# A change to a kernel

A Trainium2 kernel in raw Bass. Each change is traced through the code before it is run; then its result is given, and at the end why.

## The inputs

From the reference program:

~~~python
D_MODEL = 1024
BATCH = 1
SEQ = 256
DEPTH = 1
HEAD_DIM = 64
NSA_HEADS = 8
NSA_KV = 2
SWA_HEADS = 8
SWA_KV = 1
CMP_STRIDE = 16
CMP_LEN = 2 * CMP_STRIDE
CMP_HIDDEN = 256
SEL_LEN = 64
SEL_TOPN = 16
SEL_LOCAL = 2
NSA_WINDOW = 512
SWA_WINDOW = 128
Q_BLOCK = 128
D_FF = 2816
ROPE_THETA = 10000.0
RMS_EPS = 1e-6
FFN_HALF = 0.5
NEG_INF = -1e30
FORCE = 1e9
NSA_Q_W = NSA_HEADS * HEAD_DIM
NSA_KV_W = NSA_KV * HEAD_DIM
NSA_GATE_W = 3 * NSA_HEADS
SWA_Q_W = SWA_HEADS * HEAD_DIM
SWA_KV_W = SWA_KV * HEAD_DIM
IN_WIDTHS = (NSA_Q_W, NSA_KV_W, NSA_KV_W, NSA_KV_W, NSA_KV_W, NSA_KV_W, NSA_KV_W, NSA_GATE_W,
             SWA_Q_W, SWA_KV_W, SWA_KV_W, D_MODEL, D_MODEL)
DEPTH_2 = 2
MLA_HEADS = 8
MLA_NOPE = 64
MLA_ROPE = 32
MLA_V = 64
MLA_Q_RANK = 768
MLA_KV_RANK = 256
DSA_HEADS = 4
DSA_DIM = 64
IDX_HEADS = 8
IDX_DIM = 32
DSA_TOPK_MAX = 256
RET_HEADS = 4
RET_DK = 64
RET_DV = 64
RET_CHUNK = 128
D_FF_2 = 4 * D_MODEL
EPS = 1e-6
SPLITS = MLA_COLS + DSA_COLS + RET_COLS
def setup_inputs(seed=0):
    out = dict(first_inputs(seed))
    for name, value in second_inputs(seed + 1).items():
        if name != "x":
            out[name + "_2"] = value
    return out
def setup_inputs(seed=0):
    import zlib
    import numpy as np
    out = dict(_drawn_inputs(seed))
    spreads = {}
    factors = {'norm_ffn1': 3.27,
     'norm_mix': 4.522,
     'cmp_pe_k': 6.981,
     'swa_sinks': 3.746,
     'norm_ffn2': 3.803,
     'g_q_2': 6.716,
     'g_kv_2': 3.404,
     'g_ret_2': 2.904}
    for name, (base, spread) in spreads.items():
        noise = np.random.default_rng([zlib.crc32(name.encode()), seed]).standard_normal(out[name].shape)
        drawn = base * np.exp(spread * noise) if base else spread * noise
        out[name] = jnp.asarray(drawn.astype(out[name].dtype))
    for name, factor in factors.items():
        out[name] = (out[name] * factor).astype(out[name].dtype)
    return out
~~~

## The kernel

This version passes the check below. Parts that the changes do not touch are left out, as marked.

~~~python
import numpy as np
import concourse.bass as bass
from concourse import mybir
from contextlib import ExitStack
P = 128
T = 256
NT = T // P
D = 1024
KD = D // P
HD = 64
RING = 3
BODY = 6
# ... lines 13 to 16 left out
NCMP = T // 16 - 1
# ... lines 18 to 53 left out
    def perm(half, first=0):
# ... lines 55 to 68 left out
        return (np.arange(T, dtype=np.float32)[None, :] * inv(half)[rows % half][:, None]).astype(np.float64)
# ... lines 70 to 90 left out
             for g in gamma]
    put("decay", np.concatenate(decay, 1))
    return c1, c2
# ... lines 94 to 104 stand in the diff
    S += [("wout", 0, n) for n in range(4)]
    S += [("split", 2), ("stat", 2), ("ffn1", 1), ("norm", 3)]
    for l in (1, 2):
        n = 2 + 2 * l
        S += [("split", n), ("proj", l, "qi"), ("stat", n), ("proj", l, "cq0"), ("rtok", n), ("proj", l, "cq1"),
# ... lines 110 to 130 left out
def attention(l, tiles, fill, after, every):
    jobs = [(a, t, g) for a, t in tiles for g in range(len(groups(a, t)))]
    last = {(a, t): len(groups(a, t)) - 1 for a, t in tiles}
    fill = list(fill)
    S = [("s", l) + j for j in jobs[:2]]
    for n, job in enumerate(jobs):
# ... lines 137 to 142 left out
        if n:
            S.append(("pv", l) + jobs[n - 1])
            if jobs[n - 1][2] == last[jobs[n - 1][:2]]:
                S.append(("o", l) + jobs[n - 1][:2])
        if fill and n % every == 1:
            S.append(fill[0])
            S += after.get(fill.pop(0), [])
    S += [("pv", l) + jobs[-1], ("o", l) + jobs[-1][:2]]
# ... lines 151 to 158 stand in the diff
        "rk": [(1992, 256)], "rq": [(1736, 256)], "rv": [(2248, 256)], "rg": [(2504, 256)],
        "cq0": [(0, 256)], "cq1": [(256, 256)], "cq2": [(512, 256)], "ckv": [(768, 256)]}
def pieces(l, name):
    return PROJ[(0, name)] if l == 0 else PROJ[name]
NORM_GAIN = [("norm_ffn1", 0), ("norm_mix", 0), ("norm_ffn2", 0), ("norm_final", 0), ("g_mix_2", 0), ("g_mlp_2", 0),
             ("g_mix_2", 8), ("g_mlp_2", 8), ("g_final_2", 0)]
def two_blocks(nc, A, const1, const2, out):
# ... lines 166 to 169 left out
    with ctx:
        def sb(name, shape, dt=f32):
            return ctx.enter_context(nc.sbuf_tensor(name, shape, dt))
# ... lines 173 to 178 left out
        work = sb("work", [P, KD, T])
# ... lines 180 to 189 left out
        xs = sb("xs", [P, 2, 512])
# ... lines 191 to 193 left out
        negm, dsink, esink = sb("negm", [P, 3, 8]), sb("dsink", [P, 2, 8]), sb("esink", [P, 2, 8])
        rsum, coef, rinv8 = sb("rsum", [P, 8, 2, 8]), sb("coef", [P, 8]), sb("rinv8", [P, 8])
        gates = sb("gates", [P, NT, 24])
        rstd = sb("rstd", [P, 3, T])
        rtok = sb("rtok", [P, 3, NT])
        m8, cneg, gn = sb("m8", [P, 8]), sb("cneg", [P, 2, 8]), sb("gn", [P, 4, 8])
        cmp_w2k, cmp_w2v = sb("cmp_w2k", [P, 2, 2, HD]), sb("cmp_w2v", [P, 2, HD])
        bias1 = sb("bias1", [P, 2])
        gkT = sb("gkT", [P, 2, 2, CP])
        gvT = sb("gvT", [P, 2, 2, 4, CP])
        kcR = sb("kcR", [P, 2, CP])
        xpe_hi, xpe_lo = hid_hi[:, 0:2, 0:480], hid_lo[:, 0:2, 0:480]
        scr = sb("scr", [P, 9728])
        def region(at, *shape):
# ... lines 208 to 214 left out
        sig_gate = region(0, 16, T)
# ... lines 216 to 220 left out
        vsl, vwn, svt = region(6912, 2, P), region(7168, 2, P), region(7424, 2, HD)
# ... lines 222 to 227 left out
        vm = region(6144, 2, 512)
        avt, wit = region(7168, 2, HD), region(7296, 2, 8)
        krR = region(7312, 1, T)
# ... lines 231 to 236 stand in the diff
        wflat = work[:, :, :].rearrange("p a b -> p (a b)")
        x2 = wflat[:, 0:1024].rearrange("p (v g t) -> p v g t", v=2, g=2)[:, :, :, :]
        xpe = wflat[:, 1024:1024 + 480]
        vblk = wflat[:, 1536:2048]
        xin = wflat.rearrange("p (t f) -> p t f", t=NT)
# ... lines 242 to 257 left out
        bank = [ctx.enter_context(nc.psum_tensor(f"bank{i}", [P, 512], f32)) for i in range(8)]
        acc = bank[0:4]
        raw_ready = [sem(f"raw_ready{i}") for i in range(RING)]
        hi_ready, lo_ready = sem("hi_ready"), sem("lo_ready")
        slab_done = sem("slab_done")
# ... lines 263 to 270 left out
        sq_ready, sq_sum, pool_step = sem("sq_ready"), sem("sq_sum"), sem("pool_step")
# ... lines 272 to 288 left out
        slabs, SL = [], {}
# ... lines 290 to 301 left out
        def job(key, b=None, freed_by=None, of_slab=False):
            if b is None:
                b = 4 + _next[0] % 4
                _next[0] += 1
            if of_slab:
                READY[key] = (slab_done, len(slabs))
            else:
                _use[b] += 1
                READY[key] = (bank_ready[b], _use[b])
            JOB[key] = (b, _free[b])
            if b in LASTFREE:
                SPECIAL[key] = LASTFREE.pop(b)
            if freed_by is None:
                _free[b] += 1
            else:
                LASTFREE[b] = freed_by
        XSC, RO, BUFUSE = {}, {}, {}
# ... lines 319 to 321 left out
        HN = {}
# ... lines 323 to 333 left out
        for st in STEPS:
# ... lines 335 to 376 left out
            elif kind == "proj":
# ... lines 378 to 380 left out
                if name == "misc":
                    if l:
# ... lines 383 to 385 left out
                        XSC[(l, "kr")] = (st, 2)
                    else:
                        bring(st, [(0, "sk")], 2)
# ... lines 389 to 395 stand in the diff
                elif name in ("qi", "aq", "rk", "rq"):
                    bring(st, [(l, name)], {"qi": 1, "aq": 0, "rk": 1, "rq": 0}[name])
# ... lines 398 to 402 left out
            elif kind == "ukv":
                slab(st)
                for n in range(6):
                    job(st + (n,), of_slab=(n == 5))
            elif kind == "rope":
                RO[st[1:]] = len(RO)
                job(st)
            elif kind == "cmp1":
# ... lines 411 to 416 stand in the diff
                    bring(st, [(0, "kc")], 2)
            elif kind == "gate":
                slab(st)
                job(st, of_slab=True)
# ... lines 421 to 477 left out
        def take(pe, key):
            b, frees = JOB[key]
            if frees:
                pe.wait_ge(bank_free[b], frees)
            if key in SPECIAL:
                pe.wait_ge(BYNAME[SPECIAL[key][0]], SPECIAL[key][1])
            return bank[b]
        def filled(key):
            return READY[key][0]
        def await_bank(eng, key):
            eng.wait_ge(*READY[key])
            return bank[JOB[key][0]]
        def freed(key):
            return bank_free[JOB[key][0]]
        def free_count(key):
            b, frees = JOB[key]
            return bank_free[b], frees + 1
# ... lines 495 to 503 left out
        def halves(ap):
            return ap.rearrange("p (a t) -> p a t", a=2)
        def split_jobs(st):
            if st[0] == "ot":
# ... lines 508 to 514 stand in the diff
                c64 = (cos_p[:, :], sin_p[:, :])
            pick = {"sk": (src, 1, P, "perm64", c64, skT), "kc": (src, 1, P, "perm64", c64, kcR), "k": (src, 2, P, "perm64", c64, kT),
                    "nq0": (src, 2, P, "perm64", c64, nqT[:, 0:2]), "nq1": (src, 2, P, "perm64", c64, nqT[:, 2:4]),
                    "sq0": (src, 2, P, "perm64", c64, sqT[:, 0:2]), "sq1": (src, 2, P, "perm64", c64, sqT[:, 2:4]),
# ... lines 519 to 525 left out
            a, n, rows, perm, tabs, dst = pick[name]
# ... lines 527 to 554 left out
        def load_slab(sp, s):
# ... lines 556 to 559 left out
            if kind == "proj":
# ... lines 561 to 563 left out
                dst = raw[:, slot, 0:KD * width].rearrange("p (k c) -> p k c", k=KD)
# ... lines 565 to 589 left out
            dst = raw[:, slot, 0:k * src.shape[2]].rearrange("p (k c) -> p k c", k=k)
# ... lines 591 to 605 left out
        def _(sp):
# ... lines 607 to 609 left out
            def body(first, it, kinds):
                for j in range(BODY):
# ... lines 612 to 617 left out
                    dst = raw[:, n % RING, :].rearrange("p (k c) -> p k c", k=src.shape[1])
# ... lines 619 to 646 left out
        def _(pool):
# ... lines 648 to 651 left out
            nc.gpsimd.memset(gkT[:, :, :, :], 0.0).then_inc(pool_setup, 1)
            nc.gpsimd.memset(gvT[:, :, :, :, :], 0.0).then_inc(pool_setup, 1)
            nc.gpsimd.memset(kcR[:, :, :], 0.0).then_inc(pool_setup, 1)
            nc.gpsimd.memset(rsum[:, :, :, :], 0.0).then_inc(pool_setup, 1)
            stepped = [0]
# ... lines 657 to 664 stand in the diff
                        stepped[0] += 1
                        pool.wait_ge(pool_step, stepped[0])
                    else:
                        ins.then_inc(sq_sum, 1)
# ... lines 669 to 676 stand in the diff
                        if l == 0:
                            pool.wait_ge(trig, 2)
                            scaled(l, "64", (cos_p[:, :], sin_p[:, :]), rstd[:, 0, :])
# ... lines 680 to 684 left out
                if st[0] == "rank":
                    for name in ("cq0", "cq1", "cq2", "ckv"):
                        pool.wait_ge(*free_count(("proj", st[1], name)))
# ... lines 688 to 690 left out
                if st[0] == "rope":
                    r = RO[st[1:]]
                    src, n, nrow, _, (cos, _), dst = rotation(*st[1:])
                    pool.wait_ge(*free_count(XSC[st[1:]][0]))
# ... lines 695 to 712 left out
        def _(act):
# ... lines 714 to 727 left out
            for l in range(2):
                act.dma_start(gret[:, l, :], A["g_ret_2"][l:l + 1, :].to_broadcast([P, T])).then_inc(small_in, 16)
# ... lines 730 to 733 left out
            def split(s, it=0, free=True):
                act.wait_ge(raw_ready[s % RING], RAWC[s] + 16 * (BODY // RING) * it)
                if free:
                    act.wait_ge(slab_done, s - SPLIT + 1 + BODY * it)
                n = width(s)
                nc.scalar.activation(w_hi[:, s % SPLIT, 0:n], raw[:, s % RING, 0:n], ACT.Copy).then_inc(hi_ready, 1)
            def ahead(s):
                while nxt[0] <= min(s + 2, NSLAB - 1):
                    split(nxt[0], free=nxt[0] >= SPLIT)
                    nxt[0] += 1
# ... lines 744 to 747 left out
            def hidden(st, i, buf, it=0):
                act.wait_ge(hid_ready, FF[st][0] + i + 1 + 2 * it)
                nc.scalar.activation(hid_hi[:, buf, :], hid[:, buf, :], ACT.Copy).then_inc(hidh_ready, 1)
            def squares(st, i, buf, it=0):
                b, frees = JOB[("f", st[1], i)]
# ... lines 753 to 759 stand in the diff
                if kind == "split":
                    n = st[1]
                    g0 = GROW[NORM_GAIN[n][0]] + NORM_GAIN[n][1]
                    act.wait_ge(*free_count(("gains", 0 if n == 0 else 1)))
                    for b in range(4):
# ... lines 765 to 772 stand in the diff
                        act.wait_ge(h_ready, HN[n] + b + 1)
                        nc.scalar.activation(sq[:, 2 * b:2 * b + 2, :], hT[:, 2 * b:2 * b + 2, :], ACT.Square).then_inc(sq_ready, 1)
                    pb = await_bank(act, st)
                    nc.scalar.activation(rstd[:, 0, :], pb[:, 0:T], ACT.Sqrt, bias=bias1[:, 0:1], scale=1.0 / D).then_inc(freed(st), 1)
                elif kind == "stat":
                    pb = await_bank(act, st)
                    nc.scalar.activation(rstd[:, 0, :], pb[:, 0:T], ACT.Sqrt, bias=bias1[:, 0:1], scale=1.0 / D).then_inc(freed(st), 1)
                    if st[1] == 0:
                        act.wait_ge(setup, 5)
                        nc.scalar.activation(sin_p[:, :], red, ACT.Sin).then_inc(trig, 1)
                        nc.scalar.activation(cos_p[:, :], ang, ACT.Sin, bias=bias1[:, 1:2], scale=-1.0).then_inc(trig, 1)
                elif kind == "rtok":
                    pb = await_bank(act, st)
                    if st[1] > 0:
                        nc.scalar.activation(rtok[:, 0, :], pb[:, 0:T:P], ACT.Copy)
                        nc.scalar.activation(rtok[:, 1, :], pb[:, 0:T:P], ACT.Copy, scale=1.0 / 16).then_inc(freed(st), 1)
                    else:
                        nc.scalar.activation(rtok[:, 2, :], pb[:, 0:T:P], ACT.Copy).then_inc(freed(st), 1)
                elif kind == "ffn1":
# ... lines 792 to 801 left out
                    first, bodies = 1, (FF1 - 1) // body
                    if s0 < RING:
                        turn(first, 0)
                        first, bodies = first + body, bodies - 1
# ... lines 806 to 821 left out
                elif kind == "proj":
# ... lines 823 to 828 left out
                    pb = await_bank(act, st)
                    if name == "misc" and l == 0:
                        for r in range(0, P, 64):
                            nc.scalar.activation(xs1[r:r + 64, 0, :], pb[0:64, 0:T], ACT.Copy)
                        tok = pb[:, T:T + 176].rearrange("p (t c) -> p t c", t=NT)
                        act.wait_ge(*free_count(("rtok", 1)))
                        for t in range(NT):
                            r = rtok[:, 0, t:t + 1]
# ... lines 837 to 848 stand in the diff
                            nc.scalar.activation(xs[r:r + 64, 0, 0:T], pb[0:64, 0:T], ACT.Copy)
                        for r in range(0, P, 32):
                            nc.scalar.activation(xs[r:r + 32, 0, T:2 * T], pb[64:96, 0:T], ACT.Copy)
                        for r in BEFORE[st + ("b",)]:
                            act.wait_ge(rope_done, RO[r] + 1)
                        nc.scalar.activation(xs1[0:MLA_Q, 0, :], pb[0:MLA_Q, T:2 * T], ACT.Copy).then_inc(freed(st), 1)
                        tok_job = st + ("b",)
                        tok = await_bank(act, tok_job)[:, 0:144].rearrange("p (t c) -> p t c", t=NT)
                        act.wait_ge(*free_count(("rtok", 2 + 2 * l)))
                        for t in range(NT):
                            nc.scalar.activation(avt[:, t, :], tok[:, t, 0:HD], ACT.Copy, scale=rtok[:, 0, t:t + 1])
                            last = nc.scalar.activation(wit[:, t, :], tok[:, t, HD:HD + 8], ACT.Copy, scale=rtok[:, 1, t:t + 1])
                        last.then_inc(freed(tok_job), 1)
                    elif name in ("rv", "rg"):
                        for t in range(NT):
                            last = nc.scalar.activation((rvt if name == "rv" else rgt)[:, t, :], pb[:, t * T:t * T + T],
                                                        ACT.Copy if name == "rv" else ACT.Silu, scale=rtok[:, 0, t:t + 1])
                        last.then_inc(freed(st), 1)
                    elif name in ("cq0", "cq1", "cq2", "ckv"):
                        if name == "cq0":
                            act.wait_ge(sq_sum, SS[("stat", 2 + 2 * l)] + 1)
                            act.wait_ge(r_ready, RN[("stat", 2 + 2 * l)] + 1)
                        k = 2 * ("cq0", "cq1", "cq2", "ckv").index(name)
                        nc.scalar.activation(sq[:, k:k + 2, :], halves(pb[:, :]), ACT.Square)
                        for i in range(2):
# ... lines 874 to 880 stand in the diff
                    _, l, n = st
                    ahead(SL[st])
                    for r in BEFORE[st]:
                        act.wait_ge(rope_done, RO[r] + 1)
                    pb = await_bank(act, st)
                    buf = XSC[(l, f"uq{n}")][1]
                    nc.scalar.activation(xs[0:MLA_Q, buf, :], pb[0:MLA_Q, :], ACT.Copy, scale=MLA_Q ** -0.5).then_inc(freed(st), 1)
                elif kind == "ukv":
                    ahead(SL[st])
                    act.wait_ge(*free_count(("rtok", -st[1])))
                    for t in range(NT):
                        pb = await_bank(act, st + (4 + t,))
                        nc.scalar.activation(vm[:, t, :], pb[:, :], ACT.Copy, scale=rtok[:, 2, t:t + 1]).then_inc(freed(st + (4 + t,)), 1)
                elif kind == "cmp1":
                    v = "kv".index(st[1])
                    act.wait_ge(xpe_ready, v + 1)
                    nc.scalar.activation(xpe_hi[:, v, :], xpe, ACT.Copy).then_inc(xpeh_ready, 1)
# ... lines 898 to 911 stand in the diff
                        act.wait_ge(rope_done, RO[r] + 1)
                    pb = await_bank(act, st)
                    nc.scalar.activation(xs1[:, 0, 0:32], pb[:, 0:32], ACT.Copy).then_inc(freed(st), 1)
                elif kind == "gate":
                    n = st[1]
                    ahead(SL[st])
                    act.wait_ge(*free_count(st))
                    nc.scalar.activation(sig_gate[:, 2 * n:2 * n + 2, :], sig_gate[:, 2 * n:2 * n + 2, :], ACT.Sigmoid).then_inc(sig_ready, 1)
                elif kind == "s":
# ... lines 921 to 923 left out
                    buf = q % 3
                    act.wait_ge(negm_ready, q + 1)
                    if q >= 3:
                        await_bank(act, ("t",) + ATTLIST[q - 3])
# ... lines 928 to 933 left out
                    for i, h in enumerate(heads):
                        c = slice(i * nk, i * nk + nk)
                        last = nc.scalar.activation(probs[:, buf, c], pb[:, c], ACT.Exp, bias=negm[:, buf, i:i + 1],
# ... lines 937 to 942 left out
                elif kind == "rank":
                    act.wait_ge(rank_mean, st[1])
                    for n, dim in enumerate((768, 256)):
                        last = nc.scalar.activation(rstd[:, 1 + n, :], rstd[:, 1 + n, :], ACT.Sqrt, bias=bias1[:, 0:1], scale=1.0 / dim)
# ... lines 947 to 963 left out
        def _(dve):
# ... lines 965 to 980 left out
            def ahead(s):
                while nxt[0] <= min(s + 2, NSLAB - 1):
                    split(nxt[0])
                    nxt[0] += 1
# ... lines 985 to 1018 left out
            def gated(st, i, buf, it=0):
# ... lines 1020 to 1022 left out
                V.tensor_tensor(hid[:, buf, :], silu_sb, hid[:, buf, :], ALU.mult).then_inc(hid_ready, 1)
            def relu(st, i, it=0):
                b, frees = JOB[("f", st[1], i)]
                dve.wait_ge(slab_done, SL[("f", st[1], i)] + 1 + BODY * it)
                V.scalar_tensor_tensor(halves(silu_sb), halves(bank[b][:, :]), 0.0, r2(), ALU.max, ALU.mult).then_inc(bank_free[b], 1)
            def rest(n, buf, turn):
                dve.wait_ge(hidh_ready, n + 1 + turn)
                V.tensor_tensor(hid_lo[:, buf, :], hid[:, buf, :], hid_hi[:, buf, :].bitcast(f32), ALU.subtract).then_inc(hidl_ready, 1)
            def prepare():
# ... lines 1032 to 1034 left out
                V.tensor_copy(identb[:, :], con("ident")).then_inc(setup, 1)
# ... lines 1036 to 1042 left out
                link(V.scalar_tensor_tensor(red, turns, -TWO_PI_1, ang, ALU.mult, ALU.add))
                link(V.scalar_tensor_tensor(red, turns, -TWO_PI_2, red, ALU.mult, ALU.add))
                link(V.scalar_tensor_tensor(red, turns, -TWO_PI_3, red, ALU.mult, ALU.add))
# ... lines 1046 to 1052 stand in the diff
                return V.tensor_tensor(dst.rearrange("p (h d) -> p h d", h=n), src.rearrange("p (h d) -> p h d", h=n),
                                       bc(c, n, HD), ALU.mult)
            for st in STEPS:
                kind = st[0]
                if kind == "gains":
                    pb = await_bank(dve, st)
                    c = slice(0, KD) if st[1] == 0 else slice(KD, NGAIN)
                    V.tensor_copy(gains[:, c], pb[:, c]).then_inc(freed(st), 1)
                elif kind == "split":
                    n = st[1]
                    g0 = GROW[NORM_GAIN[n][0]] + NORM_GAIN[n][1]
                    for b in range(5):
                        if b < 4:
                            up_to_date(n, b)
                        for k in (2 * b - 2, 2 * b - 1) if b else ():
# ... lines 1068 to 1073 stand in the diff
                    if st[1] == 0:
                        prepare()
                elif kind == "norm":
                    for b in range(4):
                        up_to_date(st[1], b)
                    dve.wait_ge(*free_count(st))
# ... lines 1080 to 1085 left out
                elif kind == "ffn1":
                    s0 = SL[("g", st[1], 0)]
                    with dve.Fori(0, (FF1 - 1) // 2) as it:
                        for i in (1, 2):
                            s = SL[("g", st[1], i)]
                            buf = (i - 1) % 2
# ... lines 1092 to 1114 left out
                elif kind in ("proj", "uq"):
                    ahead(SL[st])
                    if kind == "proj" and st[2] == "kcvc":
                        pb = await_bank(dve, st)
                        for v in range(2):
                            for g in range(2):
                                rows_, t0 = slice(64 * g, 64 * g + 64), v * T
                                V.tensor_tensor(x2[0:64, v, g, :], pb[rows_, t0:t0 + T], rstd[rows_, 0, :], ALU.mult)
                                last = V.tensor_tensor(x2[64:128, v, g, 0:T - 1], pb[rows_, t0 + 1:t0 + T], rstd[rows_, 0, 1:T], ALU.mult)
                        last.then_inc(freed(st), 1)
                    if kind == "proj" and st in OT:
# ... lines 1126 to 1128 left out
                        for i in range(2):
                            last = V.scalar_tensor_tensor(on_lo[:, k + i, :], pb[:, i * T:i * T + T], rank_gain(st[1], k + i),
# ... lines 1131 to 1142 left out
                elif kind == "rope":
# ... lines 1144 to 1147 left out
                    if st[2] == "kc":
                        view = [x[:, 0:32].rearrange("p (g c) -> p g c", g=2)[:, :, 0:NCMP] for x in (turn_s, pb, turn_c[:, r % 2])]
                        s_ = sin[:, 31:T:16].unsqueeze(1).to_broadcast([P, 2, NCMP])
                        dst = kcR[:, :, 0:NCMP]
# ... lines 1152 to 1160 left out
                elif kind == "cmp1":
# ... lines 1162 to 1168 left out
                    for g in range(2):
                        for a in range(2):
                            src = x2[:, v, g, 16 * a:16 * a + 240].rearrange("p (c b e) -> p b c e", b=8, e=2)[:, :, :, 0]
                            last = V.tensor_tensor(out_v[:, a, :, g, :], src, bc(gains[:, pe0 + 8 * a:pe0 + 8 * a + 8], 8, NCMP), ALU.add)
# ... lines 1173 to 1181 left out
                elif kind == "s":
# ... lines 1183 to 1185 left out
                    nh, buf = len(heads), q % 3
# ... lines 1187 to 1248 left out
                elif kind == "idx":
# ... lines 1250 to 1260 left out
                    part = score[:, t, 256:256 + nk]
                    link(V.tensor_reduce(part, rw.rearrange("p h k -> p k h"), AX.X, ALU.add))
                    turn_used[0] = None
                    first = heads[0] == 0
                    causal = con("causal")[:, 256 - nk:256]
                    link(V.tensor_tensor(score[:, t, 0:nk], part, causal if first else score[:, t, 0:nk], ALU.add))
                elif kind == "topk":
# ... lines 1268 to 1273 left out
                    if r1 == TOP_ROUNDS:
                        part = score[:, t, 256:256 + nk]
                        link(V.tensor_scalar(part, sc, 0.75 * TAKEN, NEG, ALU.is_gt, ALU.mult))
                        V.tensor_tensor(selb[:, t, 0:nk], part, con("causal")[:, 256 - nk:256], ALU.add).then_inc(sel_ready, 1)
                elif kind == "rank":
                    pb = await_bank(dve, st)
                    part = rstd[:, 1:3, :]
# ... lines 1281 to 1295 left out
                elif kind == "retv":
# ... lines 1297 to 1314 left out
                    dve.wait_ge(*free_count(("proj", l, "rg")))
                    V.tensor_tensor(mix[:, :, 768:1024], tok, rgt[:, :, :], ALU.mult).then_inc(oc_ready, 1)
                    turn_used[0] = (oc_ready, NT + l)
                elif kind in ("ot", "mixt"):
                    for key, k0, t in split_jobs(st):
# ... lines 1320 to 1322 left out
                        hi, lo = (n_hi, n_lo) if kind == "ot" else (on_hi, on_lo)
                        V.tensor_tensor(lo[:, k0:k0 + 4, c], pb[:, :].rearrange("p (k c) -> p k c", k=4),
                                        hi[:, k0:k0 + 4, c].bitcast(f32), ALU.subtract).then_inc(freed(key), 1)
                elif kind == "branch":
                    ahead(SL[("wb", 1)])
# ... lines 1328 to 1336 stand in the diff
                            dve.wait_ge(*free_count(("wb", b)))
                            V.tensor_tensor(part, part, halves(o_tmp[:, :]), ALU.add).then_inc(merged, 1)
                            turn_used[0] = (merged, b + 1)
                        if b:
                            k = slice(2 * b - 2, 2 * b)
                            dve.wait_ge(ot_hi, OT[st] + b)
                            V.tensor_tensor(on_lo[:, k, :], work[:, k, :], on_hi[:, k, :].bitcast(f32), ALU.subtract).then_inc(ot_lo, 1)
                elif kind == "y":
                    _, t, h = st
                    pb = await_bank(dve, st)
                    V.tensor_copy(yout[:, t, 512 * h:512 * h + 512], pb[:, :]).then_inc(y_ready, 1)
        @block.tensor
        def _(pe):
            MM = nc.tensor.matmul
            fresh = [None]
            def group(out, K, stat, mov, first=True, last=True):
                for k in range(K):
                    if fresh[0] is not None:
                        pe.wait_ge(*fresh[0](k))
                    for n, (a, b) in enumerate(((0, 0), (0, 1), (1, 0))):
                        mm = MM(out, stat(k, a), mov(k, b), start=(first and k == 0 and n == 0),
                                stop=(last and k == K - 1 and n == 2), skip_group_check=True)
                if K == KD:
                    fresh[0] = None
                return mm
# ... lines 1362 to 1368 left out
            def w(s, lo):
                return (wl if lo else wh)(s)
# ... lines 1371 to 1374 left out
            def features(out, s, wide, c0, n, K=KD, k0=0, xn=xn):
                return group(out, K, lambda k, lo: w(s, lo)[:, k * wide + c0:k * wide + c0 + n], lambda k, lo: xn(k0 + k, lo))
            def tokens(out, s, wide, c0, n, t):
                return group(out, KD, lambda k, lo: xn(k, lo)[:, t * P:t * P + P],
                             lambda k, lo: w(s, lo)[:, k * wide + c0:k * wide + c0 + n])
# ... lines 1380 to 1406 left out
            def stat(st):
# ... lines 1408 to 1412 left out
            ident = con("ident")
            for st in STEPS:
# ... lines 1415 to 1476 left out
                elif kind == "proj":
                    _, l, name = st
                    s = SL[st]
                    weights(s)
                    pb = take(pe, st)
                    if name == "misc" and l == 0:
# ... lines 1483 to 1492 stand in the diff
                        st = st + ("b",)
# ... lines 1494 to 1500 stand in the diff
                        mm = pair(pb, s)
                    mm.then_inc(filled(st), 1)
                elif kind == "uq":
                    if st[2] == 0:
                        for name in ("cq0", "cq1", "cq2", "ckv"):
                            pe.wait_ge(*free_count(("proj", st[1], name)))
# ... lines 1507 to 1511 left out
                    mm.then_inc(filled(st), 1)
                elif kind == "ukv":
                    s = SL[st]
                    weights(s)
                    for n in range(4):
# ... lines 1517 to 1519 left out
                        mm.then_inc(filled(st + (n,)), 1)
                    for t in range(NT):
# ... lines 1522 to 1524 left out
                        mm.then_inc(filled(st + (4 + t,)), 1)
                elif kind == "rope":
                    src, n, nrow, perm, _, _ = rotation(*st[1:])
                    pe.wait_ge(*free_count(XSC[st[1:]][0]))
# ... lines 1529 to 1533 left out
                    mm.then_inc(filled(st), 1)
                elif kind == "cmp1":
                    v = "kv".index(st[1])
                    pb = take(pe, st)
                    pe.wait_ge(xpel_ready, v + 1)
                    for half in range(2):
# ... lines 1540 to 1553 stand in the diff
                            mm = MM(pb[:, 0:32], cmp_w2k[:, m, :, :].rearrange("p a d -> p (a d)"), gkT[:, m, :, :],
                                    start=(m == 0), stop=(m == 1))
                        else:
                            mm = MM(pb[:, 0:HD], gvT[:, m, :, :, :].rearrange("p g h c -> p (g h c)"), cmp_w2v[:, m, :],
                                    start=(m == 0), stop=(m == 1))
                    mm.then_inc(filled(st), 1)
                elif kind == "gate":
                    s = SL[st]
                    weights(s)
                    pair(take(pe, st), s).then_inc(filled(st), 1)
                elif kind == "s":
# ... lines 1565 to 1567 left out
                    if g == 0:
                        need = {"slc": ("k", "nq1"), "win": ("k", "nq1"), "swa": ("sk", "sq1"), "dsa": ("ak", "aq"), "mla": ("uq3",)}[a]
                        pe.wait_ge(rope_done, max(RO[(l, u)] for u in need) + 1)
                        if a == "mla":
                            pe.wait_ge(kr_done, l)
                            pe.wait_ge(*free_count(("ukv", l, 3)))
# ... lines 1574 to 1583 left out
                    mm.then_inc(filled(st), 1)
                elif kind == "t":
                    q = ATT[st[1:]]
                    pe.wait_ge(*free_count(("s",) + st[1:]))
                    pb = take(pe, st)
                    for c in range(4):
                        mm = nc.tensor.transpose(pb[:, c * P:c * P + P], probs[:, q % 3, c * P:c * P + P], ident)
                    mm.then_inc(filled(st), 1)
                elif kind == "pv":
# ... lines 1593 to 1599 stand in the diff
                            pe.wait_ge(o_free, o - 3)
                    pe.wait_ge(*free_count(("t",) + st[1:]))
                    for i, h in enumerate(heads):
# ... lines 1603 to 1607 left out
                elif kind == "cs":
                    t = st[1]
                    pe.wait_ge(rope_done, RO[(0, "kc")] + 1)
# ... lines 1611 to 1618 left out
                    mm.then_inc(filled(st), 1)
# ... lines 1620 to 1645 left out
                elif kind == "ret":
# ... lines 1647 to 1650 left out
                    blk, first, n_q = (0, 0, T) if n < 2 else (1, P, P)
# ... lines 1652 to 1744 left out
~~~

## The check

Each version is built for the chip and then run in the instruction-level simulator with its race detector on. The run must end, and the outputs must be finite and agree with the reference within bounds. A version can fail by a data race, a semaphore race, a deadlock, NaN or inf, wrong values, a read of memory that it has not written, or a refusal by the build. The simulator fills memory that was never written with NaN and refuses most reads of bytes that still belong to an earlier tile.

## Change 1, to the kernel above

~~~diff
--- before.py
+++ after.py
@@ -94,11 +94,12 @@
 def schedule():
     S = [("gains", 0)] + [("x", b) for b in range(4)]
     S += [("split", 0), ("stat", 0), ("ffn1", 0), ("gains", 1), ("split", 1)]
-    S += [("proj", 0, "nq0"), ("stat", 1), ("proj", 0, "kcvc"), ("rtok", 1), ("proj", 0, "misc"), ("proj", 0, "ksl"),
-          ("rope", 0, "nq0"), ("proj", 0, "kwn"), ("rope", 0, "sk"), ("proj", 0, "sq0"), ("rope", 0, "k"),
+    S += [("proj", 0, "nq0"), ("stat", 1), ("proj", 0, "kcvc"), ("rtok", 1), ("proj", 0, "misc"), ("proj", 0, "kk"),
+          ("rope", 0, "nq0"), ("proj", 0, "vv"), ("rope", 0, "sk"), ("proj", 0, "sq0"), ("rope", 0, "k"),
           ("proj", 0, "nq1"), ("rope", 0, "sq0"), ("proj", 0, "sq1"), ("rope", 0, "nq1"), ("rope", 0, "sq1")]
     fill = [("cmp1", "k"), ("cmp1", "v")] + [("gate", n) for n in range(8)]
-    after = {("cmp1", "k"): [("cmp2", "k")], ("cmp1", "v"): [("cmp2", "v"), ("rope", 0, "kc")]}
+    after = {("cmp1", "v"): [("cmpt", "k")], ("gate", 0): [("cmp2", "k"), ("cmpt", "v")],
+             ("gate", 1): [("cmp2", "v"), ("rope", 0, "kc")]}
     S += attention(0, [("slc", 0), ("slc", 1), ("win", 0), ("win", 1), ("swa", 0), ("swa", 1)], fill, after, 2)
     S += [("cs", 0), ("cs", 1), ("ct", 0), ("ct", 1), ("o", 0, "cmp", 0), ("o", 0, "cmp", 1)]
     S += [("ot", "a", 0), ("ot", "a", 1), ("ot", "b", 0), ("ot", "b", 1), ("branch",)]
@@ -151,8 +152,8 @@
     for f in fill:
         S += [f] + after.get(f, [])
     return S
-PROJ = {(0, "kcvc"): [(512, 256)], (0, "misc"): [(1816, 128), (1280, 24)], (0, "ksl"): [(768, 256)],
-        (0, "kwn"): [(1024, 256)], (0, "nq0"): [(0, 64), (256, 64), (64, 64), (320, 64)],
+PROJ = {(0, "kcvc"): [(512, 256)], (0, "misc"): [(1816, 128), (1280, 24)], (0, "kk"): [(768, 128), (1024, 128)],
+        (0, "vv"): [(896, 128), (1152, 128)], (0, "nq0"): [(0, 64), (256, 64), (64, 64), (320, 64)],
         (0, "nq1"): [(128, 64), (384, 64), (192, 64), (448, 64)],
         (0, "sq0"): [(1304, 256)], (0, "sq1"): [(1560, 256)],
         "misc": [(1312, 64), (1696, 32), (1376, 64), (1728, 8), (1024, 32)], "qi": [(1440, 256)], "aq": [(1056, 256)],
@@ -231,6 +232,7 @@
         mix = region(7568, 2, D)
         rvt = sb("rvt", [P, 2, T])
         rgt = sb("rgt", [P, 2, T])
+        cmp_h = rgt[0:2 * NCMP, :, :]
         o_tmp = turn_s
         selb = sb("selb", [P, NT, T], bf16)
         score = probsT
@@ -389,7 +391,7 @@
                 elif name in ("cq0", "cq1", "cq2", "ckv"):
                     OT[st] = ohi[0]
                     ohi[0] += 1
-                elif name == "kwn":
+                elif name == "kk":
                     bring(st, [(0, "k")], 0)
                 elif name in ("nq0", "nq1", "sq0", "sq1"):
                     bring(st, [(0, name)], {"nq0": 1, "nq1": 0, "sq0": 1, "sq1": 1}[name])
@@ -411,6 +413,8 @@
                 slab(st + (0,))
                 slab(st + (1,))
                 job(st, of_slab=True)
+            elif kind == "cmpt":
+                job(st)
             elif kind == "cmp2":
                 job(st)
                 if st[1] == "k":
@@ -508,7 +512,7 @@
                 return [(st, 0 if st[1] == "a" else 4, st[2])]
             return [(st + (b,), 4 * b, st[2]) for b in range(2)]
         def rotation(l, name):
-            buf = XSC[(l, name)][1]
+            buf = XSC[(l, "k" if name == "kk" else name)][1]
             src = xs1 if buf == 2 else xs[:, buf, :].rearrange("p (a t) -> p a t", a=2)
             c64, c32, c96 = tab[l]["64"], tab[l].get("32"), tab[l].get("96")
             if name == "kc":
@@ -657,8 +661,10 @@
             def scaled(l, name, table, r):
                 for dst, src in zip(tab[l][name], table):
                     nc.gpsimd.tensor_tensor(dst, src, r, ALU.mult).then_inc(tab_ready, 1)
-            def add_up(parts):
+            def add_up(parts, quarters=None):
                 for n, (a, b) in enumerate(parts):
+                    if quarters is not None and n < 3:
+                        pool.wait_ge(sq_ready, quarters + n + 2)
                     ins = nc.gpsimd.tensor_tensor(sq[:, a, :], sq[:, a, :], sq[:, b, :], ALU.add)
                     if n < len(parts) - 1:
                         ins.then_inc(pool_step, 1)
@@ -669,8 +675,7 @@
             for st in STEPS:
                 if st[0] == "stat":
                     n = st[1]
-                    pool.wait_ge(sq_ready, HN[n] + 4)
-                    add_up([(slice(0, 4), slice(4, 8)), (slice(0, 2), slice(2, 4)), (0, 1)])
+                    add_up([(slice(0, 2), slice(2, 4)), (slice(0, 2), slice(4, 6)), (slice(0, 2), slice(6, 8)), (0, 1)], HN[n])
                     if n in (1, 4, 6):
                         l = n // 2 - 1 if n > 1 else 0
                         pool.wait_ge(r_ready, RN[st] + 1)
@@ -753,7 +758,6 @@
                 act.wait_ge(bank_free[b], frees + 1 + it)
                 nc.scalar.activation(hid[:, buf, :], silu_sb, ACT.Square)
                 nc.scalar.activation(hid_hi[:, buf, :], silu_sb, ACT.Square).then_inc(hidh_ready, 1)
-            ahead(-1)
             act.wait_ge(pool_setup, 8)
             for st in STEPS:
                 kind = st[0]
@@ -765,8 +769,9 @@
                         act.wait_ge(h_ready, HN[n] + b + 1)
                         for k in (2 * b, 2 * b + 1):
                             nc.scalar.activation(n_hi[:, k, :], hT[:, k, :], ACT.Copy, scale=gains[:, g0 + k:g0 + k + 1]).then_inc(norm_h, 1)
-                    for b in range(4):
                         nc.scalar.activation(sq[:, 2 * b:2 * b + 2, :], hT[:, 2 * b:2 * b + 2, :], ACT.Square).then_inc(sq_ready, 1)
+                    if n == 0:
+                        ahead(-1)
                 elif kind == "norm":
                     n = st[1]
                     for b in range(4):
@@ -837,12 +842,11 @@
                             nc.scalar.activation(svt[:, t, :], tok[:, t, 0:HD], ACT.Copy, scale=r)
                             last = nc.scalar.activation(gates[:, t, :], tok[:, t, HD:HD + 24], ACT.Sigmoid, scale=r)
                         last.then_inc(freed(st), 1)
-                    elif name in ("ksl", "kwn"):
-                        half = 0 if name == "ksl" else T
-                        nc.scalar.activation(xs[:, 0, half:half + T], pb[:, 0:T], ACT.Copy)
+                    elif name == "vv":
                         for t in range(NT):
-                            last = nc.scalar.activation((vsl if name == "ksl" else vwn)[:, t, :], pb[:, T + t * P:T + t * P + P], ACT.Copy,
-                                                        scale=rtok[:, 0, t:t + 1])
+                            for i, dst in enumerate((vsl, vwn)):
+                                c = t * T + i * P
+                                last = nc.scalar.activation(dst[:, t, :], pb[:, c:c + P], ACT.Copy, scale=rtok[:, 0, t:t + 1])
                         last.then_inc(freed(st), 1)
                     elif name == "misc":
                         for r in range(0, P, 64):
@@ -874,7 +878,7 @@
                             last = nc.scalar.activation(on_hi[:, k + i, :], pb[:, i * T:i * T + T], ACT.Copy, scale=rank_gain(l, k + i))
                         last.then_inc(ot_hi, 1)
                     else:
-                        buf = XSC[(l, name)][1]
+                        buf = XSC[(l, "k" if name == "kk" else name)][1]
                         scale = 0.125 if name in ("nq0", "nq1", "sq0", "sq1", "aq", "rk") else 1.0
                         nc.scalar.activation(xs[:, buf, :], pb[:, :], ACT.Copy, scale=scale).then_inc(freed(st), 1)
                 elif kind == "uq":
@@ -898,14 +902,15 @@
                     ahead(SL[st + (0,)])
                     ahead(SL[st + (1,)])
                     pb = await_bank(act, st)
-                    src = pb[:, 0:60].rearrange("p (m c) -> p m c", m=2)
+                    nc.scalar.activation(cmp_h[:, v, :], pb[0:2 * NCMP, 0:T], ACT.Gelu_apprx_tanh).then_inc(freed(st), 1)
+                elif kind == "cmpt":
+                    pb = await_bank(act, st)
                     for m in range(2):
-                        tile = src[:, m, :].rearrange("p (g c) -> p g c", g=2)
-                        if v == 0:
-                            last = nc.scalar.activation(gkT[:, m, :, 0:NCMP], tile, ACT.Gelu_apprx_tanh)
+                        src = pb[:, m * P:m * P + 2 * NCMP].rearrange("p (g c) -> p g c", g=2)
+                        if st[1] == "k":
+                            last = nc.scalar.activation(gkT[:, m, :, 0:NCMP], src, ACT.Copy)
                         else:
-                            last = nc.scalar.activation(gvT[:, m, :, :, 0:NCMP], tile.unsqueeze(2).to_broadcast([P, 2, 4, NCMP]),
-                                                        ACT.Gelu_apprx_tanh)
+                            last = nc.scalar.activation(gvT[:, m, :, :, 0:NCMP], src.unsqueeze(2).to_broadcast([P, 2, 4, NCMP]), ACT.Copy)
                     last.then_inc(freed(st), 1)
                 elif kind == "cmp2" and st[1] == "k":
                     for r in BEFORE[st]:
@@ -1046,7 +1051,6 @@
                 V.tensor_scalar(red, red, PI_LOW, -PI_LOW, ALU.min, ALU.max).then_inc(setup, 1)
                 dve.wait_ge(setup, 4)
                 V.scalar_tensor_tensor(ang, red, -1.0, red, ALU.mult, ALU.max).then_inc(setup, 1)
-            ahead(-1)
             def bc(ap, n, m):
                 return ap.unsqueeze(2).to_broadcast([P, n, m])
             def weigh(dst, src, c, n):
@@ -1068,6 +1072,8 @@
                             dve.wait_ge(norm_h, NB[st] + k + 1)
                             V.scalar_tensor_tensor(n_lo[:, k, :], hT[:, k, :], gains[:, g0 + k:g0 + k + 1], n_hi[:, k, :].bitcast(f32),
                                                    ALU.mult, ALU.subtract).then_inc(norm_l, 1)
+                    if n == 0:
+                        ahead(-1)
                 elif kind == "stat":
                     dve.wait_ge(*free_count(st))
                     reciprocal(st)
@@ -1328,9 +1334,12 @@
                     dve.wait_ge(sig_ready, 8)
                     for b in range(5):
                         if b < 4:
+                            part = work[:, 2 * b:2 * b + 2, :]
+                            if b % 2 == 0:
+                                dve.wait_ge(slab_done, SL[("wa", b // 2)] + 1)
+                                for a in (b, b + 1):
+                                    V.tensor_tensor(work[:, 2 * a:2 * a + 2, :], halves(acc[a][:, :]), sig_gate[:, 2 * a:2 * a + 2, :], ALU.mult)
                             pb = await_bank(dve, ("wb", b))
-                            part = work[:, 2 * b:2 * b + 2, :]
-                            V.tensor_tensor(part, halves(acc[b][:, :]), sig_gate[:, 2 * b:2 * b + 2, :], ALU.mult)
                             take_turn()
                             V.tensor_tensor(halves(o_tmp[:, :]), halves(pb[:, :]), sig_gate[:, 8 + 2 * b:10 + 2 * b, :], ALU.mult)\
                                 .then_inc(freed(("wb", b)), 1)
@@ -1483,10 +1492,6 @@
                         features(pb[:, 0:T], s, 152, 0, P)
                         for t in range(NT):
                             mm = tokens(pb[:, T + 88 * t:T + 88 * t + 88], s, 152, HD, 88, t)
-                    elif name in ("ksl", "kwn"):
-                        features(pb[:, 0:T], s, 256, 0, P)
-                        for t in range(NT):
-                            mm = tokens(pb[:, T + P * t:T + P * t + P], s, 256, P, P, t)
                     elif name == "misc":
                         features(pb[0:MLA_Q, 0:T], s, 200, 0, MLA_Q)
                         features(pb[0:MLA_Q, T:2 * T], s, 200, 104, MLA_Q).then_inc(filled(st), 1)
@@ -1494,7 +1499,7 @@
                         pb = take(pe, st)
                         for t in range(NT):
                             mm = tokens(pb[:, 72 * t:72 * t + 72], s, 200, 96, 72, t)
-                    elif name in ("rv", "rg"):
+                    elif name in ("vv", "rv", "rg"):
                         for t in range(NT):
                             mm = tokens(pb[:, T * t:T * t + T], s, 256, 0, 256, t)
                     else:
@@ -1540,14 +1545,21 @@
                         s = SL[st + (half,)]
                         weights(s)
                         for i in range(8):
-                            for m in range(2):
-                                c = (8 * half + i) * 30
-                                mm = group(pb[:, 30 * m:30 * m + 30], 1, lambda k, lo: w(s, lo)[:, i * 256 + m * P:i * 256 + m * P + P],
-                                           lambda k, lo: (xpe_lo if lo else xpe_hi)[:, v, c:c + 30], first=(half == 0 and i == 0 and m == 0))
+                            c = (8 * half + i) * 30
+                            mm = group(pb[0:2 * NCMP, 0:256], 1, lambda k, lo: (xpe_lo if lo else xpe_hi)[:, v, c:c + 30],
+                                       lambda k, lo: w(s, lo)[:, i * 256:i * 256 + 256], first=(half == 0 and i == 0),
+                                       last=(half == 1 and i == 7))
                         mm.then_inc(slab_done, 1)
+                elif kind == "cmpt":
+                    v = "kv".index(st[1])
+                    pe.wait_ge(*free_count(("cmp1", st[1])))
+                    pb = take(pe, st)
+                    for m in range(2):
+                        mm = nc.tensor.transpose(pb[:, m * P:m * P + 2 * NCMP], cmp_h[:, v, m * P:m * P + P], ident[0:2 * NCMP, 0:2 * NCMP])
+                    mm.then_inc(filled(st), 1)
                 elif kind == "cmp2":
                     v = "kv".index(st[1])
-                    pe.wait_ge(*free_count(("cmp1", st[1])))
+                    pe.wait_ge(*free_count(("cmpt", st[1])))
                     pb = take(pe, st)
                     for m in range(2):
                         if v == 0:
@@ -1593,7 +1605,7 @@
                     _, l, a, t, g = st
                     heads, n, o = groups(a, t)[g], PVN[st[1:]], ON[st[1:4]][0]
                     if g == 0:
-                        src = {"slc": ("proj", 0, "ksl"), "win": ("proj", 0, "kwn"), "swa": ("proj", 0, "misc"),
+                        src = {"slc": ("proj", 0, "vv"), "win": ("proj", 0, "vv"), "swa": ("proj", 0, "misc"),
                                "dsa": ("proj", l, "misc", "b"), "mla": ("ukv", l, 5)}[a]
                         pe.wait_ge(*free_count(src))
                         if o >= 4:
~~~

### Trace

1. Hunks in order.
 - `schedule`: `ksl`/`kwn` become `kk`/`vv`. New `cmpt` steps; `cmp2` and `("rope", 0, "kc")` move behind `gate 0` and `gate 1`.
 - `PROJ`: columns of `kk` and `vv`.
 - `cmp_h`: a view of `rgt`, 30 partitions.
 - `bring` for `k` now hangs on `kk`; `cmpt` gets a job; `rotation` maps the name.
 - `add_up` and Pool `stat`: three chained adds with waits on `sq_ready` at quarters.
 - ACT and DVE `ahead(-1)` move into split 0; ACT squares move into the quarter loop.
 - ACT evacuations of `vv`, `kk`, `cmp1`, `cmpt`.
 - DVE `branch`: the `acc` products move in front of `await_bank`, two banks at a time.
 - PE: `vv` uses the token path, `cmp1` swaps its operands, `cmpt` transposes, and `cmp2` and `pv` wait on new keys.

2. Columns. Widths 512, then six of 128, put kc at 512, vc 640, ksl 768, vsl 896, kwn 1024, vwn 1152. So `kk` = 768..895 and 1024..1151, and `vv` = 896..1023 and 1152..1279. On PE, `kk` reaches the final `pair(pb, s)`. ACT copies all 512 columns to `xs[:, 0, :]`, scale 1.0, with ksl in the first half and kwn in the second, the layout the old halves gave. `vv` puts token tile t at `pb[:, T*t:T*t+T]`; ACT reads c = 0, 128, 256, 384 for (t,i) = (0,0), (0,1), (1,0), (1,1) into `vsl[:,0]`, `vwn[:,0]`, `vsl[:,1]`, `vwn[:,1]`. Correct.

3. Is `xs` buffer 0 still free and full when `rope k` reads it? `bring(st, [(0, "k")], 0)` ties `k` to `("proj", 0, "kk")`, and rope waits `free_count(XSC[...][0])`, incremented by the general ACT branch. `nq1`, the next user of buffer 0, stands after `rope k` in the list. The scale of `vv` is `rtok[:, 0]`; ACT waited for `("rtok", 1)` in `misc`, which precedes. `pv` waits for the freeing of `vv`, whose last activation carries the increment; ScalarE is strict FIFO, as the Trainium skill's PSUM page says. No gap here.

4. Pool sums. For n = 0, 1, 2 the waits are `HN+2`, `HN+3`, `HN+4`. Add 0 needs quarters 0 and 1 (`sq[0:4]`); add 1 needs quarter 2 (`sq[4:6]`); add 2 needs quarter 3. Add 3 folds 1 into 0 with no fresh quarter. Adds 0 to 2 each increment `pool_step` and are waited for; add 3 increments `sq_sum`. That orders the Q7 cores and leaves `sq_sum` at one per stat. A call without `quarters` skips the new waits.

5. Could an earlier square overwrite `sq` still being read? A square of quarter b now follows `h_ready >= HN[n] + b + 1` instead of all four. For split 1, `hT` is updated from ffn1, which consumed the statistic of stat 0, so PE's read of `sq` is over. Later splits likewise follow their blocks. The declaration of `sq` is left out, so an alias cannot be examined.

6. `ahead(-1)` in split 0 handles slabs 0 and 1. On ACT it follows the quarter loop; on DVE it follows `n_lo` for the last k. Does anybody need those slabs sooner? Steps before are `gains` and `x`; `stat 0` follows, then ffn1 needs the slabs. ACT's loop needs only DVE's `h_ready`, while of ACT, DVE's loop needs only the `norm_h` of quarters already issued. DVE reaches `ahead` after ACT can reach its own. No cycle.

7. `cmp1` on PE. Stationary `xpe[:, v, c:c+30]`, moving `w[:, i*256:i*256+256]`, out `pb[0:30, 0:256]`. NCMP = 15, so 2*NCMP = 30. First trip half 0, i 0: c = 0, start set on its first of three products. Middle half 1, i 0: c = 240, neither flag. Last half 1, i 7: c = 450, ending at 480, stop on the third product. The three products remain hi·hi, hi·lo, lo·hi. 256 columns fit a 512-column bank, and one start clears quadrant 0 of that bank; no other group is open in it. The old form gave [hidden, (g c)]; this gives [(g c), hidden].

8. Gelu writes `cmp_h[:, v, :]`, [30, 256], from `pb[0:30, 0:256]`: matching shapes, and partitions 30 to 127 of the bank are not read. `cmpt` on PE waits `free_count(("cmp1", ...))`, which that activation increments. Transpose: in [30, 128], identity [30, 30], out `pb[:, m*128 : m*128+30]`, [128, 30] fp32. The pairing trouble of 1- and 2-byte transposes does not concern 4-byte elements. ACT reads exactly these 30 columns as (g, c) into `gkT[..., 0:15]` or broadcast into `gvT`; `pool_setup` 8 covers the zeroed tails. `cmp2` now waits for `cmpt`, so it does not read the zeros.

9. Does `cmp_h` clash with `rgt`? `rgt` is written by `rg`, in layers 1 and 2. ACT has by then awaited `("cmpt", "v")`, which PE raises after its last read. DVE's use of `rgt` comes after `rg`. Disjoint in time.

10. Order and banks. In the fill list: `cmp1 k`, `cmp1 v`, `cmpt k`, `gate 0`, `cmp2 k`, `cmpt v`, `gate 1`, `cmp2 v`, `rope kc`. Every producer precedes its consumer. `cmpt` takes a rotating bank from 4..7, is filled once by the second transpose and freed once by ACT at the same step, so `bank_ready` and `bank_free` advance by one each. For these steps PE waits on frees from earlier list entries only, and ACT on fills at or before its own step. Could the tail be lost? `attention` ends with a loop that appends remaining fills with their `after`. `cs` waits for `rope kc`, which lies in the attention list.

11. `branch`. For b = 0 DVE waits `slab_done >= SL[("wa",0)]+1` and reads `acc[0]`, `acc[1]`; b = 1 no wait; b = 2 waits `wa 1` and reads `acc[2]`, `acc[3]`. This needs `wa n` to finish banks 2n and 2n+1. The PE lines for `wa` are left out. The slab arithmetic fits: `work` is KD chunks, two per bank, and two slabs for eight chunks give four chunks each; `("wb", 1)` with four `wb` jobs shows the same pairing. If `wa` split the contraction instead, the early read would be wrong, but nothing printed says so.

12. Reuse in `branch`. `work[:, 6:8]`, i.e. `wflat` 1536..2047, is `vblk`. Its write now comes at b = 2, after `wa 1`, which PE issues after `("o", 0, "cmp", 1)`; MATMULs complete in program order, so those reads are done. The later add reads `part` after a wait on the freeing of `wb b`, an increment of a later DVE instruction than the product, so the product has landed. `merged` still counts one per b, and `sig_ready` 8 stands in front.

13. Weighing. No fault was found in the printed lines. The riskiest new access is DVE's early read of `acc[b + 1]` in `branch`, closed by `dve.wait_ge(slab_done, SL[("wa", b // 2)] + 1)` if a slab holds two banks; next is the `cmp_h` path, closed by `pe.wait_ge(*free_count(("cmp1", st[1])))`. The forecast is that the version passes, with the unseen `wa` lines and the `sq` declaration as the remaining doubt.

Verdict before the run: it passes the check (chance of passing: 86 in 100).

### Result

The version passed the check.

## Why change 1 passed

A near version was refused by the build:

~~~text
AssertionError: ran out of SBUF while allocating tensor rgt (dt.float32[128, 2, 256]); need 2048B, have 1920B (base=227424, top=229344)
  line 1754, in kernel: two_blocks(nc, given, const1, const2, out)
  line 235, in two_blocks: rgt = sb("rgt", [P, 2, T])
  line 173, in sb: return ctx.enter_context(nc.sbuf_tensor(name, shape, dt))
~~~

From that version to this one:

~~~diff
--- before.py
+++ after.py
@@ -201,5 +201,4 @@
         cmp_w2k, cmp_w2v = sb("cmp_w2k", [P, 2, 2, HD]), sb("cmp_w2v", [P, 2, HD])
         bias1 = sb("bias1", [P, 2])
-        cmp_h = sb("cmp_h", [2 * NCMP, 2, 256])
         gkT = sb("gkT", [P, 2, 2, CP])
         gvT = sb("gvT", [P, 2, 2, 4, CP])
@@ -234,4 +233,5 @@
         rvt = sb("rvt", [P, 2, T])
         rgt = sb("rgt", [P, 2, T])
+        cmp_h = rgt[0:2 * NCMP, :, :]
         o_tmp = turn_s
         selb = sb("selb", [P, NT, T], bf16)
@@ -513,5 +513,5 @@
             return [(st + (b,), 4 * b, st[2]) for b in range(2)]
         def rotation(l, name):
-            buf = XSC[(l, name)][1]
+            buf = XSC[(l, "k" if name == "kk" else name)][1]
             src = xs1 if buf == 2 else xs[:, buf, :].rearrange("p (a t) -> p a t", a=2)
             c64, c32, c96 = tab[l]["64"], tab[l].get("32"), tab[l].get("96")
@@ -879,5 +879,5 @@
                         last.then_inc(ot_hi, 1)
                     else:
-                        buf = XSC[(l, name)][1]
+                        buf = XSC[(l, "k" if name == "kk" else name)][1]
                         scale = 0.125 if name in ("nq0", "nq1", "sq0", "sq1", "aq", "rk") else 1.0
                         nc.scalar.activation(xs[:, buf, :], pb[:, :], ACT.Copy, scale=scale).then_inc(freed(st), 1)
~~~

The version holds most narrowly on SBUF space. `cmp_h = rgt[0:2 * NCMP, :, :]` gives the new Gelu result a home without allocating anything.

The near version gave it a tensor of its own, `sb("cmp_h", [2 * NCMP, 2, 256])`. That is 2·256·4 = 2048 B per partition, reserved on all partitions although only 30 are used. The message then reports `rgt` needing 2048 B with 1920 B left (229344 − 227424), 128 B short. Without that tensor the base at `rgt` would be 225376 by count, so `rgt` fits and leaves 1920 B. The printed `selb` takes 2·256·2 = 1024 B of those. The deciding rule, that `sb` tensors must fit below `top`, comes from the message.

Sharing bytes is sound only if the two uses are apart in time. `rgt` is first written by `rg`, which the schedule has only in layers 1 and 2. ACT has by then waited for `("cmpt", "v")` in `await_bank(act, st)`, and PE raises that count with its last transpose of `cmp_h`. PE in turn waits `free_count(("cmp1", st[1]))` before reading.

On a chip. No chip run of this version is shown, and a pass in the simulator leaves that open.

The trace in hindsight. Step 9 decided it: it shows that the `rgt` bytes are free while `cmp_h` uses them. The trace never counted SBUF, and step 13 ranked the `acc[b + 1]` read as the riskiest access, so the narrowest margin, space, was missed. No step's conclusion is false, but the last sentence of step 8 is wrong as worded: `cmp2` reads all of `gkT[:, m, :, :]` into 32 columns, the zeroed tails included, and its wait only keeps it from reading zeros in place of the copied columns. Step 2 rested on the body of `pair`, step 5 on the declaration of `sq`, and steps 11 and 12 on the PE lines of `wa` and the readers of `vblk`; all are left out. The pass settles these doubts for the simulator only, including whether `wa` fills two banks per slab.

To carry over. When a change adds a buffer to a kernel whose SBUF is nearly full, check whether it allocates or is a view. For a view whose owner is used only later, check that the owner's first write is ordered after the view's last read.
